# A change to a kernel

A Trainium2 kernel in Tile for eight cores. Each change is traced through the code before it is run; then its result is given, and at the end why.

## The inputs

From the reference program:

~~~python
D_MODEL = 1024
BATCH = 1
SEQ = 1024
DEPTH = 1
MIX_WIDTH = D_MODEL
HGRN_WIDTH = MIX_WIDTH // 2
CONV_WIDTH = MIX_WIDTH - HGRN_WIDTH
HGRN_HEAD_DIM = 128
HGRN_HEADS = HGRN_WIDTH // HGRN_HEAD_DIM
CONV_GROUPS = 4
CONV_GROUP_DIM = CONV_WIDTH // CONV_GROUPS
CONV_TAPS = 3
CHUNK = 64
IN_COLS = 4 * HGRN_WIDTH + 3 * CONV_WIDTH
PEER_HEADS = 8
PEER_NKEYS = 128
PEER_EXPERTS = PEER_NKEYS * PEER_NKEYS
PEER_QDIM = 256
PEER_HALF = PEER_QDIM // 2
PEER_TOPK = 16
TOKEN_BLOCK = 128
EPS = 1e-6
kernel_name = "hymba_hgrn2_shortconv_peer_adaln"
_drawn_inputs = setup_float32
def setup_float32(seed: int = 0) -> dict:
    key = jax.random.key(0)
    ks = jax.random.split(key, 17)
    f32 = jnp.float32
    D = D_MODEL
    return {
        "x": jax.random.normal(ks[0], (BATCH, SEQ, D), f32),
        "c": jax.random.normal(ks[1], (BATCH, D), f32),
        "w_ada": jax.random.normal(ks[2], (DEPTH, D, 6 * D), f32) * (0.5 * D ** -0.5),
        "b_ada": jax.random.normal(ks[3], (DEPTH, 6 * D), f32) * 0.02,
        "norm1_w": 1.0 + 0.02 * jax.random.normal(ks[4], (DEPTH, D), f32),
        "w_in": jax.random.normal(ks[5], (DEPTH, D, IN_COLS), f32) * D ** -0.5,
        "hgrn_lb_logits": jax.random.normal(ks[6], (DEPTH + 1, HGRN_WIDTH), f32) * 0.5,
        "hgrn_onorm_w": 1.0 + 0.02 * jax.random.normal(ks[7], (DEPTH, HGRN_WIDTH), f32),
        "conv_w": jax.random.normal(ks[8], (DEPTH, CONV_TAPS, CONV_WIDTH), f32) * CONV_TAPS ** -0.5,
        "conv_onorm_w": 1.0 + 0.02 * jax.random.normal(ks[9], (DEPTH, CONV_WIDTH), f32),
        "w_out": jax.random.normal(ks[10], (DEPTH, MIX_WIDTH, D), f32) * MIX_WIDTH ** -0.5,
        "norm2_w": 1.0 + 0.02 * jax.random.normal(ks[11], (DEPTH, D), f32),
        "peer_w_query": jax.random.normal(ks[12], (DEPTH, D, PEER_HEADS * PEER_QDIM), f32) * D ** -0.5,
        "peer_sub_keys": jax.random.normal(ks[13], (DEPTH, PEER_HEADS, 2, PEER_NKEYS, PEER_HALF), f32) * PEER_HALF ** -0.5,
        "peer_u": jax.random.normal(ks[14], (DEPTH, PEER_EXPERTS, D), f32) * D ** -0.5,
        "peer_v": jax.random.normal(ks[15], (DEPTH, PEER_EXPERTS, D), f32),
        "final_norm_w": 1.0 + 0.02 * jax.random.normal(ks[16], (D,), f32),
    }
def setup_float32(seed=0):
    import zlib
    import numpy as np
    out = dict(_drawn_inputs(seed))
    spreads = {}
    factors = {'norm1_w': 3.2,
     'hgrn_onorm_w': 51.003,
     'conv_onorm_w': 117.301,
     'final_norm_w': 26.598,
     'norm2_w': 22.288}
    for name, (base, spread) in spreads.items():
        noise = np.random.default_rng([zlib.crc32(name.encode()), seed]).standard_normal(out[name].shape)
        drawn = base * np.exp(spread * noise) if base else spread * noise
        out[name] = __import__('jax').numpy.asarray(drawn.astype(out[name].dtype))
    for name, factor in factors.items():
        out[name] = (out[name] * factor).astype(out[name].dtype)
    return out
def setup_inputs():
    return {k: jnp.asarray(v).astype(jnp.bfloat16) for k, v in setup_float32(0).items()}
~~~

## The kernel

This version passes the check below. Parts that the changes do not touch are left out, as marked.

~~~python
from contextlib import ExitStack
from concourse import mybir, bass
BF = mybir.dt.bfloat16
F32 = mybir.dt.float32
I32 = mybir.dt.int32
U16 = mybir.dt.uint16
ALU = mybir.AluOpType
ACT = mybir.ActivationFunctionType
AX = mybir.AxisListType
RG = [list(range(8))]
EPS = 1e-6
def input_shard_spec():
    ab = ("core_a", "core_b")
    abh = ("core_a", "core_b", "hbm")
    return {
        "hgrn_lb_logits": (None, ab),
        "hgrn_onorm_w": (None, ab),
        "conv_w": (None, None, ab),
        "conv_onorm_w": (None, ab),
        "peer_w_query": (None, None, abh),
        "peer_sub_keys": (None, abh, None, None, None),
        "peer_u": (None, abh, None),
        "peer_v": (None, abh, None),
    }
def after(tc, later, earlier, sync=False):
    cls = mybir.DependencyClass.Sync if sync else mybir.DependencyClass.NoSync
    tc.add_manual_dep(later.ins, earlier.ins.name, mybir.DependencyInfo(cls, mybir.DependencyReason.DATA), reason="order")
def exchange(tc, out, in_, pattern, rearrange=False):
    with tc.collective(replica_groups=RG, shared_outs=[out], sems=1) as cc:
        (sem,) = cc.sems
        kw = {"rearrange": pattern} if rearrange else {"repeat": pattern}
        inc = cc.remote_dma_broadcast_einops(out, in_, remote_sem=sem, **kw)
        cc.wait_inc(sem, inc, acquire=[out])
AG = "R p f -> S p R f"
A2A = "R p S f -> S p R f"
def kernel(tc, ins, outs):
    nc = tc.nc
    V, S, G, T = nc.vector, nc.scalar, nc.gpsimd, nc.tensor
    pid = nc.partition_id()
    head = pid // 2
    half = pid % 2
    slot = pid * half
    def act(out, in_, f, **kw):
        return S.activation(out, in_, f, **kw)
    P = tc.sbuf_pool(name="persist", bufs=1)
    PS = tc.psum_pool(name="ps", bufs=1)
    with P as per, PS as psp, ExitStack() as regions:
        EN = mybir.EngineType
        regions.enter_context(tc.manual_schedule(engines={EN.PE, EN.DVE, EN.Activation, EN.Pool}))
        def bank(dt=F32, shape=(128, 512), tag="A", bufs=5):
            return psp.tile(list(shape), dt, name="bk" + tag, tag=tag, bufs=bufs)
        def tbank(shape, dt):
            return psp.tile(list(shape), dt, name="tb", tag="T", bufs=3)
        identf = per.tile([128, 128], F32, name="identf")
        ident = per.tile([128, 128], BF, name="ident")
        ones = per.tile([128, 128], BF, name="ones")
        onesf = per.tile([128, 128], F32, name="onesf")
        iota0 = per.tile([128, 128], BF, name="iota0")
        iota1 = per.tile([128, 128], BF, name="iota1")
        iotai = per.tile([128, 4, 128], I32, name="iotai")
# ... lines 61 to 63 left out
        G.affine_select(out=identf[:], in_=onesf[:], pattern=[[-1, 128]], compare_op=ALU.is_equal,
                        fill=0.0, base=0, channel_multiplier=1)
        G.affine_select(out=ident[:], in_=ones[:], pattern=[[-1, 128]], compare_op=ALU.is_equal,
                        fill=0.0, base=0, channel_multiplier=1)
        G.iota(iotai[:], pattern=[[0, 4], [1, 128]], base=0, channel_multiplier=0)
        V.tensor_copy(iota0[:], iotai[:, 0, :])
        V.tensor_scalar(iota1[:], iotai[:, 0, :], 1.0, None, op0=ALU.add)
        epst = per.tile([128, 2], F32, name="epst")
        V.memset(epst[:, 0:1], 1024 * EPS)
        V.memset(epst[:, 1:2], 128 * EPS)
        def rsqrt(out, in_, col):
            act(out, in_, ACT.Ln, bias=epst[:, col:col + 1])
            act(out, out, ACT.Exp, scale=-0.5)
        UT = [per.tile([128, 8, 128], BF, name=f"UT{e}", tag=f"uv{e}") for e in range(16)]
        wq = per.tile([128, 8, 256], BF, name="wq")
        keysT = per.tile([128, 2, 128], BF, name="keysT")
        vT1 = per.tile([128, 20], F32, name="vT1")
        vT = per.tile([128, 21], F32, name="vT")
        modA = per.tile([128, 8, 2], F32, name="modA")
        modB = per.tile([128, 8, 4], F32, name="modB")
        a2 = per.tile([128, 8], F32, name="a2")
        g2bc = per.tile([128, 1024], F32, name="g2bc")
        fwg = per.tile([128, 256], F32, name="fwg")
        blk = per.tile([128, 128], F32, name="blk")
        x1T = per.tile([128, 8, 128], F32, name="x1T")
        h2T = per.tile([128, 2, 8, 64], BF, name="h2T")
        hAt = per.tile([128, 2, 8, 512], BF, name="hAt")
        hA = [hAt[:, s] for s in range(2)]
        with tc.sbuf_pool(name="front", bufs=1) as fr:
            vec1 = fr.tile([20, 128], BF, name="vec1")
            vecs = fr.tile([21, 128], BF, name="vecs")
            wadaA = fr.tile([128, 8, 256], BF, name="wadaA", tag="wA")
            wadaB = fr.tile([128, 8, 512], BF, name="wadaB", tag="wb")
            xh = fr.tile([128, 4, 1024], BF, name="xh", tag="xh")
            win = fr.tile([128, 8, 7, 128], BF, name="win", tag="win")
            xo = fr.tile([128, 1024], BF, name="xo")
            keys = fr.tile([128, 2, 128], BF, name="keys")
            wout = fr.tile([128, 8, 1024], BF, name="wout")
            r128 = lambda ap: ap.rearrange("o (r c) -> (o r) c", c=128)
            wa = ins["w_ada"][0].rearrange("(k p) n -> p k n", p=128)
            S.dma_start(out=vec1[0:8, :], in_=r128(ins["c"][:, :]))
            S.dma_start(out=vec1[8:10, :], in_=r128(ins["b_ada"][:, bass.ds(pid * 256, 256)]))
            S.dma_start(out=vec1[10:18, :], in_=r128(ins["norm1_w"][:, :]))
            S.dma_start(out=vec1[18:20, :], in_=ins["hgrn_lb_logits"][:, :])
            for t in range(4):
                nc.sync.dma_start(out=xh[:, t, :], in_=ins["x"][0, bass.ds(half * 512 + t * 128, 128), :])
            for q in range(2):
                nc.sync.dma_start(out=wadaA[:, 4 * q:4 * q + 4, :], in_=wa[:, 4 * q:4 * q + 4, bass.ds(pid * 256, 256)])
            vecB = fr.tile([4, 128], BF, name="vecB")
            small = ((0, 8, r128(ins["norm2_w"][:, :])), (8, 1, ins["hgrn_onorm_w"][:, :]),
                     (9, 3, ins["conv_w"][0]), (12, 1, ins["conv_onorm_w"][:, :]),
                     (13, 8, ins["final_norm_w"][:].rearrange("(r c) -> r c", c=128)))
            queue = []
            def paced(out, in_, depth):
                d = nc.sync.dma_start(out=out, in_=in_)
                if len(queue) >= depth:
                    after(tc, d, queue[-depth], sync=True)
                queue.append(d)
                return d
            def late_loads(gate):
                for b in (1, 2, 0, 5, 6, 4, 3):
                    src = ins["w_in"][0, :, bass.ds(head * 128 + 512 * b, 128)]
                    d = nc.sync.dma_start(out=win[:, :, b, :], in_=src.rearrange("(k p) c -> p k c", p=128))
                    after(tc, d, gate, sync=True)
                    queue.append(d)
                    if b == 0:
                        for lo_, n_, v_ in small:
                            nc.sync.dma_start(out=vecs[lo_:lo_ + n_, :], in_=v_)
                        nc.sync.dma_start(out=vecB[:], in_=r128(ins["b_ada"][:, bass.ds(2048 + pid * 512, 512)]))
                for q in range(4):
                    paced(wadaB[:, 2 * q:2 * q + 2, :], wa[:, 2 * q:2 * q + 2, bass.ds(2048 + pid * 512, 512)], 4)
            ustage = []
            def load_table(tiles):
                for u in tiles:
                    paced(u, ins["peer_u"][0, len(ustage) * 128:(len(ustage) + 1) * 128, :], 3)
                    ustage.append(u)
            def gated_load(gate, out, in_):
                after(tc, paced(out, in_, 3), gate, sync=True)
            wo = ins["w_out"][0].rearrange("(k p) d -> p k d", p=128)
            scanm = fr.tile([128, 8, 64], F32, name="scanm")
            V.memset(scanm[:], 1.0)
            V.memset(scanm[:, :, 0:1], 0.0)
            sg9 = fr.tile([128, 9, 128], BF, name="sg9")
            ug = fr.tile([128, 9, 4], BF, name="ug")
            V.memset(sg9[:, 0, :], 0.0)
            V.memset(ug[:, 0, :], 0.0)
            bcum = fr.tile([128, 9], F32, name="bcum")
            V.memset(bcum[:, 0:1], 0.0)
            cmask = fr.tile([128, 64], F32, name="cmask")
            for z in range(2):
                G.affine_select(out=cmask[64 * z:64 * z + 64, :], in_=onesf[64 * z:64 * z + 64, 0:64], pattern=[[1, 64]],
                                compare_op=ALU.is_ge, fill=0.0, base=0, channel_multiplier=-1)
            kt = fr.tile([128, 4, 8, 64], BF, name="kt", tag="kt")
            G.memset(kt[:], 0.0)
            sc = fr.tile([128, 4, 128], BF, name="sc")
            G.memset(sc[:], 0.0)
            G.affine_select(out=blk[:], in_=onesf[:], pattern=[[-4, 32], [0, 4]], compare_op=ALU.is_ge, fill=0.0, base=0, channel_multiplier=1)
            G.affine_select(out=blk[:], in_=blk[:], pattern=[[4, 32], [0, 4]], compare_op=ALU.is_ge, fill=0.0, base=3, channel_multiplier=-1)
            cact = fr.tile([128, 8], BF, name="cact")
            ce = fr.tile([128, 8], F32, name="ce")
            def silu_c():
                act(ce[:], vT1[:, 0:8], ACT.Exp, scale=-1.0)
                V.tensor_scalar(ce[:], ce[:], 1.0, None, op0=ALU.add)
                V.reciprocal(ce[:], ce[:])
                V.tensor_mul(cact[:], ce[:], vT1[:, 0:8])
            def modulation(w, cols, bias, mp):
                for n in range(cols):
                    for k in range(8):
                        T.matmul(mp[:, n:n + 1], lhsT=w[:, k, n * 128:(n + 1) * 128], rhs=cact[:, k:k + 1],
                                 start=(k == 0), stop=(k == 7))
                mine = fr.tile([128, cols], F32, name=f"mine{cols}")
                gate = V.tensor_add(mine[:], mp, bias)
                return mine, gate
            lbd = fr.tile([128, 4], F32, name="lbd")
            lb, loml, keoff = lbd[:, 0:1], lbd[:, 2:3], lbd[:, 3:4]
            def lower_bound():
                V.tensor_sub(lbd[:, 0:1], vT1[:, 19:20], vT1[:, 18:19])
                V.tensor_sub(lbd[:, 1:2], vT1[:, 18:19], vT1[:, 19:20])
                act(lbd[:, 0:2], lbd[:, 0:2], ACT.Exp)
                act(lbd[:, 2:3], lbd[:, 1:2], ACT.Ln, bias=onesf[:, 0:1])
                V.tensor_scalar(lbd[:, 0:1], lbd[:, 0:1], 1.0, None, op0=ALU.add)
                V.reciprocal(lbd[:, 0:1], lbd[:, 0:1])
                V.tensor_scalar(lbd[:, 2:3], lbd[:, 2:3], -1.0, None, op0=ALU.mult)
            ss = fr.tile([128, 4], F32, name="ss")
            rs = fr.tile([128, 4], F32, name="rs")
            junk = fr.tile([128, 1024], BF, name="junk", tag="j1")
            junk2 = fr.tile([128, 1024], BF, name="junk2", tag="j2")
            hi = fr.tile([128, 4, 128], BF, name="hi")
            lo = fr.tile([128, 4, 128], BF, name="lo")
            dg = fr.tile([128, 4, 128], F32, name="dg")
            def sumsq(t):
                if t != 1:
                    act(junk[:], xh[:, t, :], ACT.Square, accum_out=ss[:, t:t + 1])
                else:
                    V.scalar_tensor_tensor(junk2[:], xh[:, t, :], 1.0, xh[:, t, :], op0=ALU.mult, op1=ALU.mult, accum_out=ss[:, t:t + 1])
            def scales(t):
                rsqrt(rs[:, t:t + 1], ss[:, t:t + 1], 0)
                V.tensor_scalar(dg[:, t, :], identf[:], rs[:, t:t + 1], 32.0, op0=ALU.mult, op1=ALU.mult)
                V.tensor_copy(hi[:, t, :], dg[:, t, :])
                V.tensor_sub(lo[:, t, :], dg[:, t, :], hi[:, t, :])
            hT = fr.tile([128, 8, 512], BF, name="hT", tag="hT")
            H = (slice(0, 256), slice(256, 512))
# ... lines 206 to 208 left out
            def transpose_x(t):
                for d in range(8):
                    o = pts[d][:, t * 128:(t + 1) * 128]
                    w = xh[:, t, d * 128:(d + 1) * 128]
                    T.matmul(o, lhsT=w, rhs=hi[:, t, :], start=True, stop=False)
                    T.matmul(o, lhsT=w, rhs=lo[:, t, :], start=False, stop=True)
            def modulate(h):
                for d in range(8):
                    if d % 2:
                        V.tensor_scalar(hT[:, d, h], pts[d][:, h], a1[:, d:d + 1], modfA[:, d:d + 1], op0=ALU.mult, op1=ALU.add)
                    else:
                        act(hT[:, d, h], pts[d][:, h], ACT.Identity, scale=a1[:, d:d + 1], bias=modfA[:, d:d + 1])
            def warm(n):
                wt = tbank([128, 128], F32)
                for _ in range(n):
                    T.matmul(wt[:], lhsT=ones[:], rhs=ones[:], start=True, stop=True)
            sumsq(0)
            sumsq(1)
            warm(46)
            tv1 = tbank([128, 20], BF)
            T.transpose(tv1[:], vec1[:], ident[0:20, 0:20])
            V.tensor_copy(vT1[:], tv1[:])
            scales(0)
            sumsq(2)
            silu_c()
            scales(1)
            sumsq(3)
            warm(6)
            pts += [bank() if d < 5 else bank(tag="T", bufs=3) for d in range(8)]
            transpose_x(0)
            scales(2)
            transpose_x(1)
            mineA, gate = modulation(wadaA, 2, vT1[:, 8:10], pts[7][:, 508:510])
            exchange(tc, modA[:], mineA[:], AG)
            late_loads(gate)
            scales(3)
            transpose_x(2)
            lower_bound()
            a1 = fr.tile([128, 8], F32, name="a1")
            V.scalar_tensor_tensor(a1[:], modfA[:, 8:16], 1.0, vT1[:, 10:18], op0=ALU.add, op1=ALU.mult)
            transpose_x(3)
            modulate(slice(0, 512))
            def project(b, cols=slice(0, 512), out=None, ks=range(8)):
                p = out or bank()
                for k in ks:
                    T.matmul(p[:, cols], lhsT=win[:, k, b, :], rhs=hT[:, k, cols], start=(k == 0), stop=(k == 7))
                return p
            def f512(name, dt=F32):
                return fr.tile([128, 512], dt, name=name, tag="x" if dt == F32 else name, bufs=13 if dt == F32 else 1)
            yr0 = fr.tile([128, 8, 64], BF, name="yr0")
            yr1 = fr.tile([128, 8, 64], BF, name="yr1")
            state_in, tail_in = sg9[:, 1:9, :], ug[:, 1:9, :]
            links = ExitStack()
            cc = links.enter_context(tc.collective(replica_groups=RG, shared_outs=[state_in, tail_in, modB[:], yr0[:], yr1[:], hA[0], hA[1]], sems=7))
            def post(n, out, in_, **kw):
                return n, out, cc.remote_dma_broadcast_einops(out, in_, remote_sem=cc.sems[n], **kw)
            def take(n, out, inc):
                cc.wait_inc(cc.sems[n], inc, acquire=[out])
            pf = project(1)
            fc, ee, l1, l2, sg, kk, bb, kd = [f512(n) for n in ("fc", "ee", "l1", "l2", "sg", "kk", "bb", "kd")]
            kdb = f512("kdb", BF)
            keb = f512("keb", BF)
            b3 = bb[:].rearrange("p (c s) -> p c s", c=8)
            b4 = bb[:].rearrange("p (c i s) -> p c i s", c=8, i=4)
            bmid = b4[:, :, :, 7:8]
            blast = b3[:, :, 63:64]
            blf = blast.rearrange("p c o -> p (c o)")
            kd3 = kd[:].rearrange("p (c s) -> p c s", c=8)
            scanf = scanm[:].rearrange("p a b -> p (a b)")
            def floor_f(h):
                V.tensor_scalar(fc[:, h], pf[:, h], -10.0, None, op0=ALU.max)
            def logs(h):
                act(ee[:, h], fc[:, h], ACT.Exp, scale=-1.0)
                act(l1[:, h], ee[:, h], ACT.Ln, scale=lb, bias=onesf[:, 0:1])
                act(l2[:, h], ee[:, h], ACT.Ln, bias=onesf[:, 0:1])
            def decay(hh):
                h, c = H[hh], slice(4 * hh, 4 * hh + 4)
                V.tensor_sub(l1[:, h], l1[:, h], l2[:, h])
                V.tensor_tensor_scan(bb[:, h], scanf[:, h], l1[:, h], 0.0, op0=ALU.mult, op1=ALU.add)
                V.tensor_tensor(kd3[:, c], blast[:, c].to_broadcast([128, 4, 64]), b3[:, c], op=ALU.subtract)
            def exps(h):
                act(sg[:, h], l2[:, h], ACT.Exp, scale=-1.0)
                G.tensor_tensor(kk[:, h], ee[:, h], sg[:, h], op=ALU.mult)
                act(kd[:, h], kd[:, h], ACT.Exp, bias=loml)
            def keys_(h):
                V.tensor_mul(kdb[:, h], kd[:, h], kk[:, h])
            floor_f(H[0])
            logs(H[0])
            floor_f(H[1])
# ... lines 298 to 300 left out
            decay(1)
            exps(H[1])
            V.tensor_tensor_scan(bcum[:, 1:9], onesf[:, 0:8], blf, 0.0, op0=ALU.mult, op1=ALU.add)
            bx = f512("bx")
            G.tensor_tensor(bx[:].rearrange("p (c s) -> p c s", c=8), b3, bcum[:, 0:8].unsqueeze(2).to_broadcast([128, 8, 64]), op=ALU.add)
            V.tensor_add(keoff, bcum[:, 8:9], loml)
            keys_(H[0])
            keys_(H[1])
            dec = fr.tile([128, 8], F32, name="dec")
            act(dec[:], blf, ACT.Exp)
            pv = bank()
            for t in range(4):
                for k in range(8):
                    T.matmul(pv[:, t * 128:(t + 1) * 128], lhsT=hT[:, k, t * 128:(t + 1) * 128], rhs=win[:, k, 2, :],
                             start=(k == 0), stop=(k == 7))
            vt = fr.tile([128, 4, 128], BF, name="vt")
            S.copy(vt[:].rearrange("p a b -> p (a b)"), pv[:])
            tv = tbank([128, 21], BF)
            T.transpose(tv[:], vecs[:], ident[0:21, 0:21])
            V.tensor_copy(vT[:], tv[:])
            ke = f512("ke")
            act(ke[:], bx[:], ACT.Exp, scale=-1.0, bias=keoff)
            pqq = project(0)
            qs = f512("qs")
            S.copy(qs[:], pqq[:])
            kdf = []
            for i in range(4):
                n = 16 * (i + 1)
                kdf.append(f512("kdf")[:].rearrange("p (c s) -> p c s", c=8)[:, :, 0:n])
            e1 = f512("e1")
            G.tensor_tensor(e1[:].rearrange("p (c i s) -> p c i s", c=8, i=4), b4, bmid.to_broadcast([128, 8, 4, 16]), op=ALU.subtract)
            def key_gap(eng, i):
                eng.tensor_tensor(kdf[i], bmid[:, :, i, :].to_broadcast([128, 8, 16 * i + 16]), b3[:, :, 0:16 * i + 16], op=ALU.subtract)
            for i in range(3):
                key_gap(G, i)
            pc = project(5)
            def flip(src, name):
                dst = fr.tile([128, 4, 128], BF, name=name)
                tk = tbank([128, 4, 128], BF)
                for t in range(4):
                    T.transpose(tk[:, t, :], src[:, t * 128:(t + 1) * 128], ident[:])
                V.tensor_copy(dst[:], tk[:])
                return dst
            act(e1[:], e1[:], ACT.Exp)
            csb = f512("csb")
            S.copy(csb[:], pc[:])
            kdT = flip(kdb, "kdT")
            V.tensor_mul(keb[:], ke[:], kk[:])
            key_gap(V, 3)
            px = project(6)
            keT = flip(keb, "keT")
            kvp = [bank() for _ in range(2)]
            for c in range(8):
# ... lines 354 to 359 left out
            send = fr.tile([128, 128], BF, name="send")
            sent = S.copy(send[:], pse[:])
            ust = fr.tile([128, 4, 1024], BF, name="ust")
# ... lines 363 to 365 left out
            for s in range(2):
                paced(xo[64 * s:64 * s + 64, :], ins["x"][0, bass.ds(pid * 64 + 512 * s, 64), :], 3)
            got = post(0, state_in, send[:], repeat=AG)
            qt = f512("qt", BF)
            G.tensor_tensor(qt[:], e1[:], qs[:], op=ALU.mult)
            st = fr.tile([128, 8, 128], F32, name="st", tag="wA")
            stb = fr.tile([128, 7, 128], BF, name="stb")
            k3 = kk[:].rearrange("p (c s) -> p c s", c=8)
            V.tensor_copy(st[:, 0, :], kvp[0][:, 0:128])
            up = fr.tile([128, 514], F32, name="up")
            utail = fr.tile([128, 4], BF, name="utail")
            eb = f512("eb")
            for c in range(1, 7):
                z, t = c % 2, c // 2
                if c < 5:
                    n = 16 * c
                    act(kdf[c - 1], kdf[c - 1], ACT.Exp, bias=loml)
                    V.tensor_mul(kt[:, c - 1, :, 0:n], kdf[c - 1], k3[:, :, 0:n])
                V.scalar_tensor_tensor(st[:, c, :], st[:, c - 1, :], dec[:, c:c + 1], kvp[z][:, t * 128:(t + 1) * 128],
                                       op0=ALU.mult, op1=ALU.add)
                if c == 1:
                    V.tensor_mul(up[:, 2:514], px[:], csb[:])
            act(eb[:], bb[:], ACT.Exp)
            act(bx[:], bx[:], ACT.Exp)
            V.tensor_copy(utail[:, 0:2], up[:, 512:514])
            V.tensor_sub(utail[:, 2:4], up[:, 512:514], utail[:, 0:2])
            take(*got)
            qd = f512("qd", BF)
            G.tensor_tensor(qd[:], eb[:], qs[:], op=ALU.mult)
            qx = f512("qx", BF)
            G.tensor_tensor(qx[:], bx[:], qs[:], op=ALU.mult)
            got = post(1, tail_in, utail[:], repeat=AG)
            S.copy(stb[:, 0:4], st[:, 0:4, :])
            S.copy(stb[:, 4:7], st[:, 4:7, :])
            sin = fr.tile([128, 128], BF, name="sin")
            S.copy(sin[:], sg9[:, bass.ds(slot, 1), :].rearrange("p a b -> p (a b)"))
            pg = project(3)
            pb = project(4)
            psc = bank()
            for c in range(8):
                z, t = c % 2, c // 2
                for i in range(4):
                    T.matmul(psc[64 * z:64 * z + 64, t * 128 + 64 * z + 16 * i:t * 128 + 64 * z + 16 * i + 16], lhsT=kt[:, i, c, :],
                             rhs=qt[:, c * 64 + 16 * i:c * 64 + 16 * i + 16], start=True, stop=True)
            ps4 = psc[:].rearrange("p (t u) -> p t u", t=4)
            for z in range(2):
                sl = slice(64 * z, 64 * z + 64)
                V.tensor_tensor(sc[sl, :, sl], ps4[sl, :, sl], cmask[sl, :].unsqueeze(1).to_broadcast([64, 4, 64]), op=ALU.mult)
            yc = f512("yc")
            def tap0(lo_, hi_):
                act(yc[:, lo_:hi_], up[:, lo_:hi_], ACT.Copy, scale=vT[:, 9:10])
            def tap(j, lo_, hi_):
                V.scalar_tensor_tensor(yc[:, lo_:hi_], up[:, lo_ + j:hi_ + j], vT[:, 9 + j:10 + j], yc[:, lo_:hi_], op0=ALU.mult, op1=ALU.add)
            tap0(2, 512)
            gs = f512("gs")
            ge = f512("ge")
            V.tensor_scalar(ge[:], pg[:], -40.0, None, op0=ALU.max)
            act(ge[:], ge[:], ACT.Exp, scale=-1.0)
            tap(1, 2, 512)
            tap(2, 2, 512)
            won = fr.tile([128, 2], F32, name="won")
            r128f = float(128.0 ** 0.5)
            V.tensor_scalar(won[:, 0:1], vT[:, 8:9], r128f, None, op0=ALU.mult)
            V.tensor_scalar(won[:, 1:2], vT[:, 12:13], r128f, None, op0=ALU.mult)
            take(*got)
            V.tensor_add(up[:, 0:2], ug[:, bass.ds(slot, 1), 0:2].rearrange("p a b -> p (a b)"), ug[:, bass.ds(slot, 1), 2:4].rearrange("p a b -> p (a b)"))
            V.tensor_scalar(yc[:, 0:2], up[:, 0:2], vT[:, 9:10], None, op0=ALU.mult)
            tap(1, 0, 2)
            tap(2, 0, 2)
            V.tensor_mul(yc[:], yc[:], pb[:])
            po = bank()
            for t in range(4):
                T.matmul(po[:, t * 128:(t + 1) * 128], lhsT=vt[:, t, :], rhs=sc[:, t, :], start=(t == 0), stop=False)
            for c in range(1, 8):
                T.matmul(po[:, c * 64:(c + 1) * 64], lhsT=stb[:, c - 1, :], rhs=qd[:, c * 64:(c + 1) * 64], start=False, stop=False)
            T.matmul(po[:], lhsT=sin[:], rhs=qx[:], start=False, stop=True)
            sqo = f512("sqo", BF)
            act(sqo[:], po[:], ACT.Square)
            act(ge[:], ge[:], ACT.Ln, bias=onesf[:, 0:1])
            act(ge[:], ge[:], ACT.Exp, scale=-1.0)
            warm(5)
            pn = bank()
            T.matmul(pn[:], lhsT=ones[:], rhs=sqo[:], start=True, stop=True)
            ro = f512("ro")
            rsqrt(ro[:], pn[:], 1)
            tvB = tbank([128, 4], BF)
            T.transpose(tvB[:], vecB[:], ident[0:4, 0:4])
            vTB = fr.tile([128, 4], F32, name="vTB")
            V.tensor_copy(vTB[:], tvB[:])
            mineB, _ = modulation(wadaB, 4, vTB[:], bank(shape=(128, 4), tag="T", bufs=3)[:])
            warm(16)
            V.scalar_tensor_tensor(gs[:], pg[:], won[:, 0:1], ge[:], op0=ALU.mult, op1=ALU.mult)
            os_ = f512("os")
            V.tensor_mul(os_[:], po[:], gs[:])
            yT0 = fr.tile([128, 8, 64], BF, name="yT0")
            sent0 = V.tensor_mul(yT0[:].rearrange("p a b -> p (a b)"), os_[:], ro[:])
            sq = f512("sq", BF)
            act(sq[:], yc[:], ACT.Square)
            pq = bank()
            T.matmul(pq[:], lhsT=ones[:], rhs=sq[:], start=True, stop=True)
            warm(24)
            rc = f512("rc")
            rsqrt(rc[:], pq[:], 1)
            got0 = post(3, yr0[:], yT0[:], rearrange=A2A)
            yT1 = fr.tile([128, 8, 64], BF, name="yT1")
            sent1 = V.scalar_tensor_tensor(yT1[:].rearrange("p a b -> p (a b)"), yc[:], won[:, 1:2], rc[:], op0=ALU.mult, op1=ALU.mult)
            got1 = post(4, yr1[:], yT1[:], rearrange=A2A)
            gotB = post(2, modB[:], mineB[:], repeat=AG)
# ... lines 474 to 476 left out
            gscr = nc.dram_tensor("gate2", [1024], F32)
            nc.sync.dma_start(out=gscr[:].rearrange("(k p) -> p k", p=128), in_=modfB[:, 24:32])
            nc.sync.dma_start(out=g2bc[:], in_=gscr[:].unsqueeze(0).to_broadcast([128, 1024]))
            fwb = fr.tile([128, 256], BF, name="fwb")
            for c in range(4):
                nc.sync.dma_start(out=fwb[c::4, :], in_=ins["final_norm_w"][256 * c:256 * c + 256].unsqueeze(0).to_broadcast([32, 256]))
            gated_load(sent1, wq[:], ins["peer_w_query"][0].rearrange("(k p) n -> p k n", p=128))
            paced(keys[:], ins["peer_sub_keys"][0, 0].rearrange("z n k -> n z k"), 3)
            ustb = fr.tile([128, 7, 1024], BF, name="ustb", tag="win")
            load_table([ustb[:, e] for e in range(4)])
            def flips(source, dve):
                for e, u in source:
                    for q in range(2):
                        tp = tbank([128, 4, 128], BF)
                        for j in range(4):
                            T.transpose(tp[:, j, :], u[:, (4 * q + j) * 128:(4 * q + j + 1) * 128], ident[:])
                        dst = UT[e][:, 4 * q:4 * q + 4, :]
                        if q and dve:
                            V.tensor_copy(dst, tp[:])
                        else:
                            S.copy(dst, tp[:])
                        yield
            table = flips(enumerate(ustage), True)
            def flip_table(n):
                for _ in range(n):
                    next(table, None)
            sq2 = fr.tile([128, 8, 128], BF, name="sq2", tag="j1")
            zx = fr.tile([128, 2, 8, 128], F32, name="zx", tag="xh")
            x1a = zx[:, 0]
            pm = [bank() for _ in range(4)]
            def mix(yr, kb, first):
                for d in range(8):
                    for h in range(4):
                        T.matmul(pm[d // 2][:, d % 2 * 128:d % 2 * 128 + 128], lhsT=wout[:, kb + h, d * 128:(d + 1) * 128],
                                 rhs=yr[:, 2 * h:2 * h + 2, :], start=(first and d % 2 == 0 and h == 0),
                                 stop=(not first and d % 2 == 1 and h == 3))
            mix(yr0, 0, True)
            xoT = fr.tile([128, 8, 128], BF, name="xoT", tag="j2")
# ... lines 515 to 527 left out
            pss = psp.tile([128, 128], F32, name="pss", tag="A", bufs=5)
# ... lines 529 to 531 left out
            r2 = fr.tile([128, 128], F32, name="r2")
# ... lines 533 to 539 left out
            x1r = fr.tile([128, 1024], F32, name="x1r", tag="kt")
            scr = nc.dram_tensor("x1scr", [128, 1024], F32)
# ... lines 542 to 558 left out
        with tc.sbuf_pool(name="late", bufs=1, reuse_waits="tile") as lt:
            hrhs = lambda s, k: hA[s].rearrange("p r (k t) -> p r k t", k=8)[:, :, k, :]
            W = lt.tile([128, 16, 8, 8, 16], BF, name="W")
            Wv = lambda i, s: W[:, i, 4 * s:4 * s + 4].rearrange("p q r t -> p r q t")
            Gr0 = lt.tile([128, 8, 16, 64], BF, name="Gr0")
            ust2 = lt.tile([128, 8, 1024], BF, name="ust2", tag="gr1")
# ... lines 565 to 568 left out
            def gemm1():
                for s in range(2):
                    for i in range(16):
                        if s == 0 and 6 <= i < 14:
                            next(table2)
                            next(table2)
                        pa = bank()
                        for k in range(8):
                            T.matmul(pa[:], lhsT=UT[i][:, k, :], rhs=hrhs(s, k), start=(k == 0), stop=(k == 7))
                        yield act(Wv(i, s), pa[:].rearrange("p (r q t) -> p r q t", r=8, q=4), ACT.Gelu)
            units = gemm1()
            done = []
            def run(n):
                for _ in range(n):
                    done.extend(x for x in [next(units, None)] if x is not None)
                return done[-1]
            def gated(s):
                for q in range(4):
                    w = W[:, :, 4 * s + q].rearrange("p i r t -> p r i t")
                    V.tensor_mul(w, w, Gr[s][:, :, :, 16 * q:16 * q + 16])
            with tc.sbuf_pool(name="route", bufs=1, reuse_waits="tile") as rt:
                qT = rt.tile([128, 2, 8, 2, 64], BF, name="qT", tag="ohj", bufs=2)
                sp = rt.tile([128, 16, 128], F32, name="sp")
# ... lines 592 to 606 left out
                tv16 = rt.tile([128, 16, 16], F32, name="tv16")
# ... lines 608 to 611 left out
                ki = rt.tile([128, 16, 16], I32, name="ki")
                kf = rt.tile([128, 8, 2, 16], F32, name="kf")
# ... lines 614 to 618 left out
                C = rt.tile([128, 8, 50], F32, name="C")
                E = rt.tile([128, 8, 50], F32, name="E")
# ... lines 621 to 629 left out
                C2 = rt.tile([128, 8, 50], F32, name="C2", tag="c2")
                tt = rt.tile([128, 8, 16], F32, name="tt")
# ... lines 632 to 635 left out
                mask = rt.tile([128, 8, 50], F32, name="mask")
                V.tensor_tensor(mask[:], C[:], tt[:, :, 15:16].to_broadcast([128, 8, 50]), op=ALU.is_ge)
                pe = rt.tile([128, 8, 50], F32, name="pe", tag="c2")
# ... lines 639 to 641 left out
                z = rt.tile([128, 8, 1], F32, name="z")
                V.tensor_reduce(z[:], pe[:], axis=AX.X, op=ALU.add)
                V.reciprocal(z[:], z[:])
                key = rt.tile([128, 8, 50], F32, name="key")
# ... lines 646 to 649 left out
                sk = rt.tile([128, 8, 16], F32, name="sk")
# ... lines 651 to 654 left out
                skr = rt.tile([128, 8, 16], F32, name="skr")
                exchange(tc, skr[:], sk[:], A2A, rearrange=True)
                pair = rt.tile([128, 3, 128], BF, name="pair")
                hi16 = skr[:].bitcast(I32).rearrange("p h a -> p (h a)")
                pi = rt.tile([128, 2, 128], I32, name="pi")
# ... lines 660 to 663 left out
                pT = rt.tile([128, 3, 128, 2], BF, name="pT")
# ... lines 665 to 669 left out
                Gr = [Gr0, lt.tile([128, 8, 16, 64], BF, name="Gr1", tag="gr1")]
                Gs = [rt.tile([128, 8, 16, 64], BF, name=f"Gs{s}", tag="g", bufs=2) for s in range(2)]
                two = lambda ap: ap.rearrange("p t (a z) -> p t a z", z=2)
                io = [t[:].rearrange("p (a z) -> p a z", z=2).unsqueeze(1).to_broadcast([128, 16, 64, 2]) for t in (iota1, iota0)]
                for s in range(2):
                    for b in range(4):
                        tb = slice(s * 64 + b * 16, s * 64 + b * 16 + 16)
                        idx = [pT[:, n, tb, :].unsqueeze(2).to_broadcast([128, 16, 64, 2]) for n in range(3)]
                        ohi = rt.tile([128, 16, 128], BF, name="ohi", tag="ohi", bufs=2)
                        ohj = rt.tile([128, 16, 128], BF, name="ohj", tag="ohj", bufs=2)
# ... lines 680 to 700 left out
            Vt = [per.tile([128, 1024], BF, name=f"V{i}", tag=f"uv{i}") for i in range(16)]
# ... lines 702 to 705 left out
            with tc.sbuf_pool(name="outp", bufs=1, reuse_waits="tile") as ot:
                x1g = ot.tile([128, 4, 256], F32, name="x1g")
                x1h = ot.tile([128, 2, 256], BF, name="x1h")
# ... lines 709 to 712 left out
                rcv = [ot.tile([128, 8, 256], BF, name=f"rcv{g}") for g in range(4)]
                fa = [ot.tile([128, 8, 256], BF, name=f"fa{g}") for g in range(4)]
# ... lines 715 to 718 left out
                with tc.collective(replica_groups=RG, shared_outs=arrivals + results, sems=13) as cc:
                    def move(n, out, in_, **kw):
                        inc = cc.remote_dma_broadcast_einops(out, in_, remote_sem=cc.sems[n], **kw)
                        return lambda: cc.wait_inc(cc.sems[n], inc, acquire=[out])
                    def gather_sum(p):
                        g, sl = pieces[p]
                        tmp = ot.tile([128, 256], F32, name="tmp", tag="tmp", bufs=2)
                        ssq = ot.tile([128, 2], F32, name="ssq", tag="ssq", bufs=2)
                        if p < 4:
                            pr = ot.tile([128, 256], F32, name="total", tag="total", bufs=2)
# ... lines 729 to 739 left out
                    def norm_out(p, pr, ssq):
                        g, sl = pieces[p]
                        pss2 = psp.tile([128, 1], F32, name="pss2", tag="T", bufs=3)
# ... lines 743 to 745 left out
                        fo = ot.tile([128, 256], BF, name="fo", tag="fo", bufs=2)
                        V.scalar_tensor_tensor(fo[sl], pr[sl], ssq[sl, 1:2], fwg[sl], op0=ALU.mult, op1=ALU.mult)
                        arrived = move(8 + p, results[p], fo[sl], repeat=AG)
                        def store():
                            arrived()
                            nc.sync.dma_start(out=ov[g // 2, g % 2, sl], in_=fa[g][sl])
# ... lines 752 to 754 left out
                    for q in range(8):
                        snd = ot.tile([128, 1024], BF, name="snd", tag="snd", bufs=3)
# ... lines 757 to 772 left out
~~~

## The check

Each version is built for the chip and then run in the instruction-level simulator with its race detector on. The run must end, and the outputs must be finite and agree with the reference within bounds. A version can fail by a data race, a semaphore race, a deadlock, NaN or inf, wrong values, a read of memory that it has not written, or a refusal by the build. The simulator fills memory that was never written with NaN and refuses most reads of bytes that still belong to an earlier tile. Tile gives a tile its slot at its first write; tiles of one tag take their slots in the order in which the code first writes them, while other ready work may be reordered; a deadlock over slots is found when the kernel is built. The race detector takes semaphore waits and drains, with what follows from them, as order. Queue order serves between TensorE's matmuls and transposes, except in the row-tile case below; on another engine it does not order a compute instruction's write after an earlier compute instruction's read, whatever the distance. It also counts as data races, when nothing orders them, two engines on one PSUM bank and 32-partition quadrant, reads included; two matmuls from different row tiles of one tiling mode into one bank and quadrant; and two Pool instructions in which different Q7 cores both read or both write the same 16 partitions, the cores being counted from each operand's start partition. A wait on an engine's compute instruction covers its earlier compute instructions. Most reads of SBUF or PSUM bytes last written under another tensor's name are refused, padding included.

## Change 1, to the kernel above

~~~diff
--- before.py
+++ after.py
@@ -120,10 +120,13 @@
                     after(tc, d, queue[-depth], sync=True)
                 queue.append(d)
                 return d
+            def load_win(b):
+                src = ins["w_in"][0, :, bass.ds(head * 128 + 512 * b, 128)]
+                return nc.sync.dma_start(out=win[:, :, b, :], in_=src.rearrange("(k p) c -> p k c", p=128))
+            load_win(1)
             def late_loads(gate):
-                for b in (1, 2, 0, 5, 6, 4, 3):
-                    src = ins["w_in"][0, :, bass.ds(head * 128 + 512 * b, 128)]
-                    d = nc.sync.dma_start(out=win[:, :, b, :], in_=src.rearrange("(k p) c -> p k c", p=128))
+                for b in (2, 0, 5, 6, 3, 4):
+                    d = load_win(b)
                     after(tc, d, gate, sync=True)
                     queue.append(d)
                     if b == 0:
@@ -232,16 +235,16 @@
             sumsq(2)
             silu_c()
             scales(1)
+            scales(2)
             sumsq(3)
             warm(6)
             pts += [bank() if d < 5 else bank(tag="T", bufs=3) for d in range(8)]
             transpose_x(0)
-            scales(2)
-            transpose_x(1)
             mineA, gate = modulation(wadaA, 2, vT1[:, 8:10], pts[7][:, 508:510])
             exchange(tc, modA[:], mineA[:], AG)
             late_loads(gate)
             scales(3)
+            transpose_x(1)
             transpose_x(2)
             lower_bound()
             a1 = fr.tile([128, 8], F32, name="a1")
@@ -265,7 +268,8 @@
             def take(n, out, inc):
                 cc.wait_inc(cc.sems[n], inc, acquire=[out])
             pf = project(1)
-            fc, ee, l1, l2, sg, kk, bb, kd = [f512(n) for n in ("fc", "ee", "l1", "l2", "sg", "kk", "bb", "kd")]
+            fc, ee, l1, l2, mm, gg, bb, kd = [f512(n) for n in ("fc", "ee", "l1", "l2", "mm", "gg", "bb", "kd")]
+            g3 = gg[:].rearrange("p (c s) -> p c s", c=8)
             kdb = f512("kdb", BF)
             keb = f512("keb", BF)
             b3 = bb[:].rearrange("p (c s) -> p c s", c=8)
@@ -281,17 +285,15 @@
                 act(ee[:, h], fc[:, h], ACT.Exp, scale=-1.0)
                 act(l1[:, h], ee[:, h], ACT.Ln, scale=lb, bias=onesf[:, 0:1])
                 act(l2[:, h], ee[:, h], ACT.Ln, bias=onesf[:, 0:1])
+                G.tensor_tensor(mm[:, h], fc[:, h], l2[:, h], op=ALU.add)
             def decay(hh):
                 h, c = H[hh], slice(4 * hh, 4 * hh + 4)
                 V.tensor_sub(l1[:, h], l1[:, h], l2[:, h])
                 V.tensor_tensor_scan(bb[:, h], scanf[:, h], l1[:, h], 0.0, op0=ALU.mult, op1=ALU.add)
-                V.tensor_tensor(kd3[:, c], blast[:, c].to_broadcast([128, 4, 64]), b3[:, c], op=ALU.subtract)
+                V.tensor_add(gg[:, h], bb[:, h], mm[:, h])
+                V.tensor_tensor(kd3[:, c], blast[:, c].to_broadcast([128, 4, 64]), g3[:, c], op=ALU.subtract)
             def exps(h):
-                act(sg[:, h], l2[:, h], ACT.Exp, scale=-1.0)
-                G.tensor_tensor(kk[:, h], ee[:, h], sg[:, h], op=ALU.mult)
-                act(kd[:, h], kd[:, h], ACT.Exp, bias=loml)
-            def keys_(h):
-                V.tensor_mul(kdb[:, h], kd[:, h], kk[:, h])
+                act(kdb[:, h], kd[:, h], ACT.Exp, bias=loml)
             floor_f(H[0])
             logs(H[0])
             floor_f(H[1])
@@ -301,11 +303,10 @@
             decay(1)
             exps(H[1])
             V.tensor_tensor_scan(bcum[:, 1:9], onesf[:, 0:8], blf, 0.0, op0=ALU.mult, op1=ALU.add)
-            bx = f512("bx")
-            G.tensor_tensor(bx[:].rearrange("p (c s) -> p c s", c=8), b3, bcum[:, 0:8].unsqueeze(2).to_broadcast([128, 8, 64]), op=ALU.add)
+            gx = f512("gx")
+            before = bcum[:, 0:8].unsqueeze(2).to_broadcast([128, 8, 64])
+            G.tensor_tensor(gx[:].rearrange("p (c s) -> p c s", c=8), g3, before, op=ALU.add)
             V.tensor_add(keoff, bcum[:, 8:9], loml)
-            keys_(H[0])
-            keys_(H[1])
             dec = fr.tile([128, 8], F32, name="dec")
             act(dec[:], blf, ACT.Exp)
             pv = bank()
@@ -318,8 +319,11 @@
             tv = tbank([128, 21], BF)
             T.transpose(tv[:], vecs[:], ident[0:21, 0:21])
             V.tensor_copy(vT[:], tv[:])
-            ke = f512("ke")
-            act(ke[:], bx[:], ACT.Exp, scale=-1.0, bias=keoff)
+            won = fr.tile([128, 2], F32, name="won")
+            r128f = float(128.0 ** 0.5)
+            V.tensor_scalar(won[:, 0:1], vT[:, 8:9], r128f, None, op0=ALU.mult)
+            V.tensor_scalar(won[:, 1:2], vT[:, 12:13], r128f, None, op0=ALU.mult)
+            act(keb[:], gx[:], ACT.Exp, scale=-1.0, bias=keoff)
             pqq = project(0)
             qs = f512("qs")
             S.copy(qs[:], pqq[:])
@@ -330,9 +334,11 @@
             e1 = f512("e1")
             G.tensor_tensor(e1[:].rearrange("p (c i s) -> p c i s", c=8, i=4), b4, bmid.to_broadcast([128, 8, 4, 16]), op=ALU.subtract)
             def key_gap(eng, i):
-                eng.tensor_tensor(kdf[i], bmid[:, :, i, :].to_broadcast([128, 8, 16 * i + 16]), b3[:, :, 0:16 * i + 16], op=ALU.subtract)
+                eng.tensor_tensor(kdf[i], bmid[:, :, i, :].to_broadcast([128, 8, 16 * i + 16]), g3[:, :, 0:16 * i + 16], op=ALU.subtract)
             for i in range(3):
                 key_gap(G, i)
+            bx = f512("bx")
+            G.tensor_tensor(bx[:].rearrange("p (c s) -> p c s", c=8), b3, before, op=ALU.add)
             pc = project(5)
             def flip(src, name):
                 dst = fr.tile([128, 4, 128], BF, name=name)
@@ -345,7 +351,6 @@
             csb = f512("csb")
             S.copy(csb[:], pc[:])
             kdT = flip(kdb, "kdT")
-            V.tensor_mul(keb[:], ke[:], kk[:])
             key_gap(V, 3)
             px = project(6)
             keT = flip(keb, "keT")
@@ -370,7 +375,6 @@
             G.tensor_tensor(qt[:], e1[:], qs[:], op=ALU.mult)
             st = fr.tile([128, 8, 128], F32, name="st", tag="wA")
             stb = fr.tile([128, 7, 128], BF, name="stb")
-            k3 = kk[:].rearrange("p (c s) -> p c s", c=8)
             V.tensor_copy(st[:, 0, :], kvp[0][:, 0:128])
             up = fr.tile([128, 514], F32, name="up")
             utail = fr.tile([128, 4], BF, name="utail")
@@ -379,8 +383,7 @@
                 z, t = c % 2, c // 2
                 if c < 5:
                     n = 16 * c
-                    act(kdf[c - 1], kdf[c - 1], ACT.Exp, bias=loml)
-                    V.tensor_mul(kt[:, c - 1, :, 0:n], kdf[c - 1], k3[:, :, 0:n])
+                    act(kt[:, c - 1, :, 0:n], kdf[c - 1], ACT.Exp, bias=loml)
                 V.scalar_tensor_tensor(st[:, c, :], st[:, c - 1, :], dec[:, c:c + 1], kvp[z][:, t * 128:(t + 1) * 128],
                                        op0=ALU.mult, op1=ALU.add)
                 if c == 1:
@@ -393,20 +396,23 @@
             qd = f512("qd", BF)
             G.tensor_tensor(qd[:], eb[:], qs[:], op=ALU.mult)
             qx = f512("qx", BF)
-            G.tensor_tensor(qx[:], bx[:], qs[:], op=ALU.mult)
+            V.tensor_tensor(qx[:], bx[:], qs[:], op=ALU.mult)
             got = post(1, tail_in, utail[:], repeat=AG)
             S.copy(stb[:, 0:4], st[:, 0:4, :])
             S.copy(stb[:, 4:7], st[:, 4:7, :])
             sin = fr.tile([128, 128], BF, name="sin")
             S.copy(sin[:], sg9[:, bass.ds(slot, 1), :].rearrange("p a b -> p (a b)"))
             pg = project(3)
-            pb = project(4)
             psc = bank()
             for c in range(8):
                 z, t = c % 2, c // 2
                 for i in range(4):
                     T.matmul(psc[64 * z:64 * z + 64, t * 128 + 64 * z + 16 * i:t * 128 + 64 * z + 16 * i + 16], lhsT=kt[:, i, c, :],
                              rhs=qt[:, c * 64 + 16 * i:c * 64 + 16 * i + 16], start=True, stop=True)
+            gs = f512("gs")
+            ge = f512("ge")
+            V.tensor_scalar(ge[:], pg[:], -40.0, None, op0=ALU.max)
+            act(ge[:], ge[:], ACT.Exp, scale=-1.0)
             ps4 = psc[:].rearrange("p (t u) -> p t u", t=4)
             for z in range(2):
                 sl = slice(64 * z, 64 * z + 64)
@@ -414,25 +420,18 @@
             yc = f512("yc")
             def tap0(lo_, hi_):
                 act(yc[:, lo_:hi_], up[:, lo_:hi_], ACT.Copy, scale=vT[:, 9:10])
-            def tap(j, lo_, hi_):
-                V.scalar_tensor_tensor(yc[:, lo_:hi_], up[:, lo_ + j:hi_ + j], vT[:, 9 + j:10 + j], yc[:, lo_:hi_], op0=ALU.mult, op1=ALU.add)
+            def tap(j, lo_, hi_, eng=V):
+                eng.scalar_tensor_tensor(yc[:, lo_:hi_], up[:, lo_ + j:hi_ + j], vT[:, 9 + j:10 + j], yc[:, lo_:hi_], op0=ALU.mult, op1=ALU.add)
             tap0(2, 512)
-            gs = f512("gs")
-            ge = f512("ge")
-            V.tensor_scalar(ge[:], pg[:], -40.0, None, op0=ALU.max)
+            act(ge[:], ge[:], ACT.Ln, bias=onesf[:, 0:1])
             act(ge[:], ge[:], ACT.Exp, scale=-1.0)
             tap(1, 2, 512)
             tap(2, 2, 512)
-            won = fr.tile([128, 2], F32, name="won")
-            r128f = float(128.0 ** 0.5)
-            V.tensor_scalar(won[:, 0:1], vT[:, 8:9], r128f, None, op0=ALU.mult)
-            V.tensor_scalar(won[:, 1:2], vT[:, 12:13], r128f, None, op0=ALU.mult)
             take(*got)
-            V.tensor_add(up[:, 0:2], ug[:, bass.ds(slot, 1), 0:2].rearrange("p a b -> p (a b)"), ug[:, bass.ds(slot, 1), 2:4].rearrange("p a b -> p (a b)"))
-            V.tensor_scalar(yc[:, 0:2], up[:, 0:2], vT[:, 9:10], None, op0=ALU.mult)
-            tap(1, 0, 2)
-            tap(2, 0, 2)
-            V.tensor_mul(yc[:], yc[:], pb[:])
+            G.tensor_tensor(up[:, 0:2], ug[:, bass.ds(slot, 1), 0:2].rearrange("p a b -> p (a b)"), ug[:, bass.ds(slot, 1), 2:4].rearrange("p a b -> p (a b)"), op=ALU.add)
+            G.tensor_scalar(yc[:, 0:2], up[:, 0:2], vT[:, 9:10], None, op0=ALU.mult)
+            tap(1, 0, 2, G)
+            tap(2, 0, 2, G)
             po = bank()
             for t in range(4):
                 T.matmul(po[:, t * 128:(t + 1) * 128], lhsT=vt[:, t, :], rhs=sc[:, t, :], start=(t == 0), stop=False)
@@ -441,24 +440,24 @@
             T.matmul(po[:], lhsT=sin[:], rhs=qx[:], start=False, stop=True)
             sqo = f512("sqo", BF)
             act(sqo[:], po[:], ACT.Square)
-            act(ge[:], ge[:], ACT.Ln, bias=onesf[:, 0:1])
-            act(ge[:], ge[:], ACT.Exp, scale=-1.0)
-            warm(5)
+            pb = project(4, ks=range(4))
             pn = bank()
             T.matmul(pn[:], lhsT=ones[:], rhs=sqo[:], start=True, stop=True)
             ro = f512("ro")
             rsqrt(ro[:], pn[:], 1)
+            project(4, out=pb, ks=range(4, 8))
+            V.scalar_tensor_tensor(gs[:], pg[:], won[:, 0:1], ge[:], op0=ALU.mult, op1=ALU.mult)
+            os_ = f512("os")
+            V.tensor_mul(os_[:], po[:], gs[:])
+            yT0 = fr.tile([128, 8, 64], BF, name="yT0")
+            sent0 = V.tensor_mul(yT0[:].rearrange("p a b -> p (a b)"), os_[:], ro[:])
+            V.tensor_mul(yc[:], yc[:], pb[:])
             tvB = tbank([128, 4], BF)
             T.transpose(tvB[:], vecB[:], ident[0:4, 0:4])
             vTB = fr.tile([128, 4], F32, name="vTB")
             V.tensor_copy(vTB[:], tvB[:])
             mineB, _ = modulation(wadaB, 4, vTB[:], bank(shape=(128, 4), tag="T", bufs=3)[:])
             warm(16)
-            V.scalar_tensor_tensor(gs[:], pg[:], won[:, 0:1], ge[:], op0=ALU.mult, op1=ALU.mult)
-            os_ = f512("os")
-            V.tensor_mul(os_[:], po[:], gs[:])
-            yT0 = fr.tile([128, 8, 64], BF, name="yT0")
-            sent0 = V.tensor_mul(yT0[:].rearrange("p a b -> p (a b)"), os_[:], ro[:])
             sq = f512("sq", BF)
             act(sq[:], yc[:], ACT.Square)
             pq = bank()
~~~

### Trace

1. Hunks in order.
 - `load_win(b)` is split out. `load_win(1)` is issued before the gate; the gated loop becomes `(2, 0, 5, 6, 3, 4)`. Touches `win` and `queue`.
 - `scales(2)` moves ahead of `sumsq(3)`. `transpose_x(1)` moves behind `modulation`. Touches `dg`, `hi`, `lo` and `pts` banks.
 - `sg`, `kk` become `mm`, `gg` (tag "x", 13 slots), with view `g3`.
 - `logs`, `decay`, `exps` are rewritten and `keys_` is dropped. Pool gets `mm`, and ScalarE writes `kdb` directly.
 - `bx` is written later, `gx` is new, `ke` is gone, `won` moves up, and `keb` is written by ScalarE.
 - `key_gap` reads `g3`; `kt` is written by ScalarE.
 - `qx` moves to VectorE. `pb = project(4)` moves behind `sqo` in two halves. The `ge` chain moves up.
 - The two-column conv head moves to Pool. `gs`, `os_` and `yT0` move ahead of `tvB`, and `yc * pb` moves down behind them; `warm(5)` goes.

2. Loads. Trips cover blocks 2, 0, 5, 6, 3, 4, plus 1 issued early: all seven of `win[:, :, b, :]`, each written once. `late_loads` appends 6 entries to `queue`, and `paced(..., 4)` reads `queue[-4]`, which exists. Block 1 is not in `queue` and has no gate. Can `project(1)` read early? It reads `win[:, k, 1, :]`, a tile access with the DMA as its tracked writer. `win` is the first tile of its tag, so the early DMA overwrites nobody. `small` and `vecB` still go out at `b == 0`, before `T.transpose(tv[:], vecs[:], ...)`.

3. Front transposes. `scales(2)` needs `ss[:, 2:3]` from `sumsq(2)`, issued before `silu_c()`. It writes `hi[:, 2, :]` and `lo[:, 2, :]`, column blocks of their own. `modulation` writes `pts[7][:, 508:510]`, inside the t=3 block. Does `transpose_x(1)` into `pts[7][:, 128:256]` collide with VectorE's read in `V.tensor_add(mine[:], mp, bias)`? They share the bank but belong to one tile, whose cross-engine accesses in a bank Tile orders. That holds the t=1, d=7 matmul until the add is done, and the add waits only for earlier matmuls, so there is no cycle. Could `start=True` spoil a sum? By the Trainium skill's PSUM page it clears bits of the whole bank, not data. The t=0 and modulation groups are closed by then, and columns 508:510 are overwritten at t=3 with `start=True`.

4. Algebra. Old `kk = ee * sg = e^-f / (1 + e^-f)`, so ln kk = -f - l2. New `mm = fc + l2 = -ln kk`, and `gg = bb + mm`.
 - `kd = blast - gg`, then `exp(kd + loml)` is the old `exp(blast - bb + loml) * kk`.
 - `keb = exp(-(gg + bcum) + keoff)` is the old `ke * kk`.
 - `kt = exp(bmid - gg + loml)` is the old product.
 Is there an overflow risk? The exponent is the old one plus ln kk ≤ 0, so it is never larger. Rounding of sums of a few hundred in fp32 is near 3e-5, far below bf16 rounding. Values agree.

5. Who writes the new operands. `mm[:, h]` is written by Pool inside `logs`, from `fc` and `l2` written just before. `decay(hh)` reads it after `logs` of the same half: half 0's lines are partly among those left out (298 to 300), but the names `logs`, `decay` and `exps` keep their signatures. `gx` and `key_gap` read `g3` after `decay(1)`, when both halves exist. `before` reads `bcum[:, 0:8]`: column 0 is memset, columns 1 to 8 come from the scan. `kdb` is full after both `exps`. `kt[:, c-1, :, 0:n]` and `kdf[c-1]` are both [128, 8, 16c] for c = 1..4; the rest of `kt` keeps its memset zeros. Pool operands here are all in SBUF. Printed readers of `kk`, `sg`, `ke`, `k3` are all gone.

6. Tag "x", first-write order: 1 fc, 2 ee, 3 l1, 4 l2, 5 mm, 6 bb, 7 gg, 8 kd, 9 gx, 10 qs, 11 e1, 12 to 14 kdf0-2, 15 bx, 16 csb, 17 kdf3, 18 eb, 19 ge, 20 yc, 21 ro, 22 gs, 23 os, 24 rc. Does tile 14 block for ever? With 13 slots it needs one release; `fc` ends at `mm` of half 1, earlier on Pool itself. Tiles 15 to 18 can take ee, l1, l2, mm, all finished in `decay(1)` or before. Live after kdf3: bb, gg, qs, e1, four kdf, bx, csb, which is ten. ge can take bb's slot after `eb`, yc gg's after `key_gap(V, 3)`, ro kd's, gs gx's, os qs's after `qx`, rc e1's after `qt`. Every release precedes its taker in program order. No slot cycle.

7. PSUM tag "A", 5 banks. New order after the kv banks: pg, psc, po, pb, pn, pq. At `pn`, live are pg, po, pb, pn, with psc read out before `po`: at most five. `pq` needs a freed bank, and `gs`, `os_`, `yc * pb` now stand before `pq`, freeing pg, po, pb. Their inputs: `gs` needs `ge` (ScalarE, before `sqo`), `yT0` needs `ro` (from `pn`, issued earlier), `yc * pb` needs the second `project`. None needs `pq`. No cycle.

8. Split `pb`. First call: k = 0..3, `start` at 0, no stop. Then `pn` with `start=True`. Second call: k = 4..7, `start=False`, stop at 7. Would `pn` clear `pb`'s bits? It clears only its own bank, and `pb` is a live tile with a bank of its own. `out or bank()` keeps `pb` if a tile object is truthy; nothing printed gives it a length of zero.

9. VectorE `qx`: `bx`, `qs` in SBUF, both full-width, written by ScalarE earlier; `bx` is written by Pool before the ScalarE `Exp`. The in-order queue of VectorE waits for that `Exp`, which is issued just before and depends on nothing later in VectorE's queue. Closes.

10. Pool conv head. `up[:, 0:2]` from `ug` at `slot`, then `yc[:, 0:2]`, `tap(1)` reading `up[:, 1:3]`, `tap(2)` reading `up[:, 2:4]`. Columns 2 and 3 come from VectorE's `up[:, 2:514]`. The ScalarE/VectorE taps touch `yc[:, 2:512]` and read `up` from column 2, so they are disjoint from Pool's writes. `V.tensor_mul(yc[:], yc[:], pb[:])` reads all of `yc`, so Tile makes it wait for Pool. All operands start at partition 0, so each Q7 core stays in its own 16 partitions. Is it legal? Everything is SBUF fp32; the conv scalars are [128, 1] pointers. The Trainium skill does not say whether Pool takes `scalar_tensor_tensor`; it bars PSUM, DVE-only paths are not listed for it. This remains a residual build risk. The register `slot` on Pool is an expression of `pid`, lowered per engine.

11. Exchange order. `take(*got)` for the tail follows `post(1, ...)` on every core, and Pool's wait stands after that post; `post(3)` is later. No core withholds a send that another's tail wait needs. Semaphore indices 0 to 4 are unchanged, one per exchange.

12. `ge` chain: VectorE max, ScalarE Exp, Ln, Exp in place on one tile, tracked. `won` reads `vT[:, 8:9]` and `vT[:, 12:13]` right after `vT` is copied, and is read much later.

13. Weighing. No race, cycle, unwritten read or wrong value follows from the printed lines. The riskiest new access is the Pool head of `yc` and `up`; its disjoint columns and the whole-tile `V.tensor_mul(yc[:], yc[:], pb[:])` close it. The remaining doubt is Pool's `scalar_tensor_tensor` at build. The forecast is a pass.

Verdict before the run: it passes the check (chance of passing: 77 in 100).

### Result

The version was refused by the build.

~~~text
ValueError: I-694: Engine Pool is invalid for TensorScalarPtr instruction. Must be DVE. A scalar_tensor_tensor runs only on the Vector engine (DVE), and the compiler refuses the program. Use nc.vector.scalar_tensor_tensor
~~~

## Trying a fix

Step 10 named this as its residual build risk: I-694 refuses Pool's `scalar_tensor_tensor`, issued by `tap(1, 0, 2, G)` and `tap(2, 0, 2, G)`. Plain Pool multiplies and adds keep the head there; the neighbouring pointer `G.tensor_scalar`, possibly the same TensorScalarPtr kind, becomes a multiply too.

~~~diff
--- before.py
+++ after.py
@@ -421,6 +421,6 @@
             def tap0(lo_, hi_):
                 act(yc[:, lo_:hi_], up[:, lo_:hi_], ACT.Copy, scale=vT[:, 9:10])
-            def tap(j, lo_, hi_, eng=V):
-                eng.scalar_tensor_tensor(yc[:, lo_:hi_], up[:, lo_ + j:hi_ + j], vT[:, 9 + j:10 + j], yc[:, lo_:hi_], op0=ALU.mult, op1=ALU.add)
+            def tap(j, lo_, hi_):
+                V.scalar_tensor_tensor(yc[:, lo_:hi_], up[:, lo_ + j:hi_ + j], vT[:, 9 + j:10 + j], yc[:, lo_:hi_], op0=ALU.mult, op1=ALU.add)
             tap0(2, 512)
             act(ge[:], ge[:], ACT.Ln, bias=onesf[:, 0:1])
@@ -430,7 +430,9 @@
             take(*got)
             G.tensor_tensor(up[:, 0:2], ug[:, bass.ds(slot, 1), 0:2].rearrange("p a b -> p (a b)"), ug[:, bass.ds(slot, 1), 2:4].rearrange("p a b -> p (a b)"), op=ALU.add)
-            G.tensor_scalar(yc[:, 0:2], up[:, 0:2], vT[:, 9:10], None, op0=ALU.mult)
-            tap(1, 0, 2, G)
-            tap(2, 0, 2, G)
+            for j in range(3):
+                part = ss[:, 2 * j - 2:2 * j] if j else yc[:, 0:2]
+                G.tensor_tensor(part, up[:, j:j + 2], vT[:, 9 + j:10 + j].to_broadcast([128, 2]), op=ALU.mult)
+                if j:
+                    G.tensor_tensor(yc[:, 0:2], yc[:, 0:2], part, op=ALU.add)
             po = bank()
             for t in range(4):
~~~

Every Pool operation of the head is now a `tensor_tensor` on SBUF fp32, a form used elsewhere. Products for taps 1 and 2 go to columns 0:2 and 2:4 of `ss`, whose printed uses end with `scales(3)`, so no space or slot is added. The sums are unchanged apart from rounding. The remaining risk is the two-dimensional broadcast of a column, or a slot or race fault that the refusal hid; a pass is likelier. Chance of passing: 82 in 100.

The patched version passed the check.

The run confirms that the head builds on Pool as `tensor_tensor` work and passes the check; the patched version was not run on a chip. The patch cures the fault and gives up only Pool's fused form, for more instructions. Whether the replaced pointer `G.tensor_scalar` would have been refused was not tested. The forecast's "on SBUF fp32" is not true of the first add: `ug` is `BF`.

## Why change 1 failed

The rule that decides the case comes from the message: a `scalar_tensor_tensor` runs only on the Vector engine. In the kernel before the change `tap` was fixed to `V`, and that protected the same arithmetic. No other line of the change puts this operation on Pool.

On a chip. The build refuses this version, so no program exists and nothing reaches a chip.

The trace in hindsight. Step 10 went wrong in its weighing. It asked "Is it legal?" and answered with memory and dtype: "Everything is SBUF fp32; the conv scalars are [128, 1] pointers." The first half is false as it stands, since `ug` is allocated as `BF`; the patched version keeps that bf16 read on Pool and passes, so this did no harm. Memory and dtype do not say whether Pool has the instruction. The step then left `scalar_tensor_tensor` on Pool open as a residual build risk, and step 13 still forecast a pass. The printed code gave a warning: every printed `scalar_tensor_tensor` in the passing kernel is on `V`, while its printed Pool arithmetic is `tensor_tensor` only. That is a sign, not proof.

Step 6 holds. Its live list rightly leaves out `kd`, which is dead after `exps`, and its order `ge`, `yc`, `ro`, `gs` is the order of the printed first writes.

To carry over. When a change passes an engine as a parameter or moves an instruction from VectorE to Pool, check that Pool accepts that instruction kind, apart from memory and dtype; `scalar_tensor_tensor` is VectorE only. An open legality question about a new engine and instruction pair should weigh heavily in the forecast.
